# A change to a kernel

A Trainium2 kernel in Tile. Each change is traced through the code before it is run; then its result is given, and at the end why.

## The inputs

From the reference program:

~~~python
D_MODEL = 2048
BATCH = 1
SEQ = 512
DEPTH = 1
HEAD_DIM = 64
Q_BLOCK = 128
RMS_EPS = 1e-6
MASK_VALUE = -1e30
ALIBI_MAX_EXP = 8.0
FOX_HEADS = 7
NSA_HEADS = 8
NSA_KV_GROUPS = 2
NSA_CMP_LEN = 32
NSA_CMP_STRIDE = 16
NSA_SEL_BLOCK = 64
NSA_TOP_N = 16
NSA_WINDOW = 512
NSA_FORCE_SCORE = 1e4
DIL_CONFIGS = ((128, 1), (512, 4), (2048, 16))
DIL_HEADS_PER_GROUP = 3
DIL_HEADS = DIL_HEADS_PER_GROUP * len(DIL_CONFIGS)
DIFF_HEADS = 4
DIFF_QK_DIM = 64
DIFF_V_DIM = 2 * DIFF_QK_DIM
MIX_WIDTH = (FOX_HEADS + NSA_HEADS + DIL_HEADS) * HEAD_DIM + DIFF_HEADS * DIFF_V_DIM
D_FF = ((8 * D_MODEL + 3 * 256 - 1) // (3 * 256)) * 256
NSA_KV = NSA_KV_GROUPS * HEAD_DIM
N_IN = sum(w for _, w in IN_SPLITS)
kernel_name = 'hybrid_parallel_head_decoder'
_drawn_inputs = setup_inputs
def setup_inputs(seed: int = 0) -> dict:
    key = jax.random.key(seed)
    ks = jax.random.split(key, 18)
    D = D_MODEL
    def nrm(k, shape, scale):
        return jax.random.normal(k, shape, jnp.float32) * scale
    return {
        'x': nrm(ks[0], (BATCH, SEQ, D), 1.0),
        'c': nrm(ks[1], (BATCH, D), 1.0),
        'ada_w': nrm(ks[2], (DEPTH, D, 6 * D), 0.5 * D ** -0.5),
        'ada_b': nrm(ks[3], (DEPTH, 6 * D), 0.02),
        'norm_mix_g': 1.0 + nrm(ks[4], (DEPTH, D), 0.02),
        'norm_ffn_g': 1.0 + nrm(ks[5], (DEPTH, D), 0.02),
        'w_in': nrm(ks[6], (DEPTH, D, N_IN), D ** -0.5),
        'fox_f_bias': 3.0 + nrm(ks[7], (DEPTH, FOX_HEADS), 0.5),
        'nsa_cmp_w1': nrm(ks[8], (DEPTH, 2, NSA_CMP_LEN * HEAD_DIM, HEAD_DIM), (NSA_CMP_LEN * HEAD_DIM) ** -0.5),
        'nsa_cmp_w2': nrm(ks[9], (DEPTH, 2, HEAD_DIM, HEAD_DIM), 1.5 * HEAD_DIM ** -0.5),
        'nsa_cmp_pos': nrm(ks[10], (DEPTH, 2, NSA_CMP_LEN, HEAD_DIM), 0.1),
        'diff_lambda': nrm(ks[11], (DEPTH, 4, DIFF_QK_DIM), 0.1),
        'diff_subln_g': 1.0 + nrm(ks[12], (DEPTH, DIFF_V_DIM), 0.02),
        'w_out': nrm(ks[13], (DEPTH, MIX_WIDTH, D), MIX_WIDTH ** -0.5),
        'ffn_w_gate': nrm(ks[14], (DEPTH, D, D_FF), D ** -0.5),
        'ffn_w_up': nrm(ks[15], (DEPTH, D, D_FF), D ** -0.5),
        'ffn_w_down': nrm(ks[16], (DEPTH, D_FF, D), D_FF ** -0.5),
        'final_norm_g': 1.0 + nrm(ks[17], (D,), 0.02),
    }
def setup_inputs(seed=0):
    import zlib
    import numpy as np
    out = dict(_drawn_inputs(seed))
    spreads = {}
    factors = {'norm_mix_g': 8.0,
     'norm_ffn_g': 8.0,
     'fox_f_bias': 3.723,
     'nsa_cmp_pos': 8.0,
     'diff_lambda': 4.813,
     'diff_subln_g': 42.997,
     'final_norm_g': 8.208}
    for name, (base, spread) in spreads.items():
        noise = np.random.default_rng([zlib.crc32(name.encode()), seed]).standard_normal(out[name].shape)
        drawn = base * np.exp(spread * noise) if base else spread * noise
        out[name] = __import__('jax').numpy.asarray(drawn.astype(out[name].dtype))
    for name, factor in factors.items():
        out[name] = (out[name] * factor).astype(out[name].dtype)
    return out
~~~

## The kernel

This version passes the check below. Parts that the changes do not touch are left out, as marked.

~~~python
import math
from collections import deque
from contextlib import ExitStack
import numpy as np
import concourse.bass as bass
import concourse.tile as tile
from concourse import mybir
from concourse._compat import with_exitstack
from concourse.masks import make_identity
F32 = mybir.dt.float32
F32R = mybir.dt.float32r
AF = mybir.ActivationFunctionType
OP = mybir.AluOpType
AX = mybir.AxisListType
S, D, DFF, NIN = 512, 2048, 5632, 5919
KT = D // 128
TB = S // 128
HD = 64
# ... lines 19 to 21 left out
FOX_Q, FOX_K, FOX_V, FOX_F = 0, 448, 896, 1344
NSA_Q, CMP_K, GATE = 1351, 1863, 2631
DIL_Q, DIL_K, DIL_V = 2655, 3231, 3807
DIFF_Q, DIFF_K, DIFF_V = 4383, 4895, 5407
NSA_SLOPE = [float(np.float32(2.0 ** (-8.0 * h / 8))) for h in range(1, 9)]
DIL_SLOPE = [float(np.float32(2.0 ** (-8.0 * h / 9))) for h in range(1, 10)]
DIFF_SLOPE = [float(np.float32(2.0 ** (-8.0 * h / 4))) for h in range(1, 5)]
LAM_INIT = 0.8 - 0.6 * math.exp(-0.0)
class Stream:
# ... lines 31 to 33 left out
        self.rb, self.sb = raw_bufs, split_bufs
    def add(self, nk, ncol, parts, views=None, patch=None, use=None, keep=False):
        self.items.append(dict(nk=nk, ncol=ncol, parts=parts, views=views, patch=patch, use=use, keep=keep))
    def load(self, n):
        nc = self.nc
        while self.loaded < min(n, len(self.items)):
            it = self.items[self.loaded]
            raw = self.pool.tile([128, 512], F32, name="wraw", tag="wraw", bufs=self.rb)
            for r0, src in it.get("rows", ()):
                nc.sync.dma_start(raw[r0:r0 + 64], src)
            dst = raw[:, 0:it["nk"] * it["ncol"]].rearrange("p (k c) -> p k c", k=it["nk"])
# ... lines 45 to 91 left out
        self.split_lo(q)
        self.split_hi(p)
class Pump:
    def __init__(self, width):
        self.width, self.waiting, self.active, self.at, self.credit = width, deque(), [], 0, 0.0
        self.n, self.ended = 0, set()
    def add(self, prep, unit):
        self.n += 1
        self.waiting.append((prep, unit, self.n))
        return self.n
    def step(self):
        if self.at >= len(self.active):
            self.at = 0
            if len(self.active) < self.width and self.waiting:
                prep, unit, n = self.waiting.popleft()
                if prep:
                    prep()
                self.active.append((unit, n))
        if not self.active:
            return False
        try:
            self.credit -= next(self.active[self.at][0])
            self.at += 1
        except StopIteration:
            self.ended.add(self.active.pop(self.at)[1])
        return True
    def prepare(self, n):
        for i in range(min(n, len(self.waiting))):
            prep, unit, k = self.waiting[i]
# ... lines 121 to 128 stand in the diff
        while n not in self.ended and self.step():
            pass
# ... lines 131 to 136 stand in the diff
for _i, _ch in enumerate(FFN_CHUNKS):
    FFN_ORDER += [("gu", p) for p in _ch if _i == 0 or p != _ch[0]]
    if _i + 1 < len(FFN_CHUNKS):
        FFN_ORDER.append(("gu", FFN_CHUNKS[_i + 1][0]))
    FFN_ORDER.append(("down", [f for p in _ch for f in (2 * p, 2 * p + 1)], _i + 1 == len(FFN_CHUNKS)))
@with_exitstack
def block_kernel(ctx: ExitStack, tc: tile.TileContext, a, out):
    nc = tc.nc
    w_in, ada_w, ada_b = a["w_in"], a["ada_w"], a["ada_b"]
    x, c = a["x"], a["c"]
    ctx.enter_context(tc.manual_schedule())
    const = ctx.enter_context(tc.tile_pool(name="const", bufs=1))
    dram = ctx.enter_context(tc.tile_pool(name="dram", bufs=1, space=bass.MemoryType.DRAM))
    psum = ctx.enter_context(tc.tile_pool(name="psum", bufs=1, space=bass.MemoryType.PSUM))
    main = ctx.enter_context(tc.tile_pool(name="main", bufs=1))
    ms = Stream(nc, main, 6, 6)
    before_ffn = ctx.enter_context(ExitStack())
    qk_pool = before_ffn.enter_context(tc.tile_pool(name="qk", bufs=1))
    def bank(tag, bufs=1):
        return psum.tile([128, 512], F32, name="ps_" + tag, tag=tag, bufs=bufs)
    def acc_bank():
        return bank("acc", 3)
    def mm(o, l, r, start, stop):
        nc.tensor.matmul(o, l, r, start=start, stop=stop)
# ... lines 161 to 164 left out
    def rows(src, r0, nk, c0, ncol, ld):
        return bass.AP(tensor=src.tensor, offset=src.offset + r0 * ld + c0,
                       ap=[[ld, 128], [128 * ld, nk], [1, ncol]])
# ... lines 168 to 172 left out
    def qk_tile():
        return qk_pool.tile([128, S], F32, name="qk", tag="qk", bufs=QK_BUFS)
# ... lines 175 to 180 left out
    for _ in range(QK_BUFS):
# ... lines 182 to 213 left out
    pb = bank("pt", 2)
# ... lines 215 to 217 left out
    pb = bank("pt", 2)
# ... lines 219 to 239 left out
        pb = bank("pt", 2)
# ... lines 241 to 284 left out
    pb = bank("pt", 2)
# ... lines 286 to 291 left out
    uh = [None] * KT
    ul = [None] * KT
    def u_tiles(k):
        uh[k] = main.tile([128, S], F32R, name="uh", tag="uh", bufs=KT)
        ul[k] = main.tile([128, S], F32R, name="ul", tag="ul", bufs=KT)
# ... lines 297 to 300 left out
        nc.scalar.activation(uh[k], v, AF.Identity, bias=H[:, k:k + 1])
# ... lines 302 to 305 left out
        pb = bank("pv")
# ... lines 307 to 323 left out
        pb = bank("pv")
# ... lines 325 to 334 left out
    mixd = [dram.tile([128, S], F32, name=f"mixd{i}") for i in range(16)]
    cumd = dram.tile([8, S], F32, name="cumd")
    wdd = dram.tile([9, S], F32, name="wdd")
    G2 = {}
    mh, ml = [None] * 16, [None] * 16
    def ada_chunks():
        late = []
        def piece(sec, q, j, box):
            def use(raw):
                if j == 0:
                    box["acc"] = const.tile([128, 512], F32, name="aacc", tag="aacc", bufs=2)
# ... lines 346 to 370 left out
        for sec in (2, 3, 4, 5):
            for q in range(4):
                box = {}
                for j in range(16):
                    yield lambda sec=sec, q=q, j=j, box=box: ms.add(
# ... lines 376 to 380 left out
    def add_ada(n):
        for _ in range(n):
            f = next(ada_more, None)
            if f:
                f()
    def mix_use(k):
        def use(raw):
            mh[k] = main.tile([128, S], F32R, name="uh", tag="uh", bufs=KT)
            ml[k] = main.tile([128, S], F32R, name="ul", tag="ul", bufs=KT)
# ... lines 390 to 396 left out
    def mix_items(k):
        if 7 <= k < 12:
            r = (2 * k - 15, 2 * k - 14)
            ms.add(1, 512, [], use=mix_w.append, keep=True)
# ... lines 401 to 441 stand in the diff
        for chunk in FFN_ORDER:
            if chunk[0] == "gu":
                for k in range(KT):
                    ms.add(1, 512, [(0, 256, rows(a["ffn_w_gate"], 128 * k, 1, 256 * chunk[1], 256, DFF)),
                                    (256, 256, rows(a["ffn_w_up"], 128 * k, 1, 256 * chunk[1], 256, DFF))])
# ... lines 447 to 480 left out
    slot = [0]
# ... lines 482 to 488 left out
    for n, (s, k) in enumerate(order):
        if k in (0, 8):
            banks = start_banks()
        for i in range(7):
            if i in (0, 4):
                hi, lo, _, _ = ms.get()
# ... lines 495 to 514 left out
    att = att_stack.enter_context(tc.tile_pool(name="att", bufs=1))
    cmp_k, cmp_v, slc_k, slc_vT, win_k, win_vT, gfT = part[1]
    nsa_q, fox_q = part[2][0:4], part[2][4:7]
# ... lines 518 to 520 left out
    T0 = att.tile([128, 256], F32, name="T0")
# ... lines 522 to 524 left out
    T1 = att.tile([128, 128], F32, name="T1")
    iota(T1, [[32, 128]], 0, -32)
    keep(T1, [[-1, 128]], 0, 1, NEG)
    T2 = att.tile([128, 128], F32, name="T2")
# ... lines 529 to 531 left out
        nc.vector.tensor_scalar(T2[b, b], T1[b, b], 4.0, None, op0=OP.mult)
# ... lines 533 to 544 left out
    def att_tile(tag, bufs, shape=(128, 512)):
        return att.tile(list(shape), F32, name="at_" + tag, tag=tag, bufs=bufs)
    def v_tile():
        return att_tile("v", 8)
    def b_tile():
# ... lines 550 to 588 stand in the diff
            pb = bank("pt", 2)
            for j in range(n // 128):
                nc.tensor.transpose(pb[:, 128 * j:128 * j + 128], ps[i][:, 128 * j:128 * j + 128], ident)
# ... lines 592 to 624 stand in the diff
            if not done:
                done.append(1)
                f()
        return g
    G = att_tile("G", 1, (128, TB, 24))
    cq8 = att_tile("cq8", 1, (128, TB, 7))
    def gates():
        pb = bank("pt", 2)
        for i in range(TB):
# ... lines 634 to 640 stand in the diff
        e = att_tile("fz", 4, (128, TB, 7))
# ... lines 642 to 652 left out
        p = att_tile("fz", 4, (128, TB, 7))
        nc.vector.tensor_scalar(p, y2, 1.0 / 17, None, op0=OP.mult)
        for q in (15, 13, 11, 9, 7, 5, 3):
            nc.vector.scalar_tensor_tensor(p, p, 1.0 / q, y2, op0=OP.add, op1=OP.mult)
# ... lines 657 to 682 stand in the diff
    w1t = [[v_tile() for _ in range(2)] for _ in range(2)]
    tk2 = [v_tile() for _ in range(2)]
    w2t = att_tile("w2t", 1, (128, 64))
    w2d = att_tile("w2d", 1, (64, 128))
# ... lines 687 to 696 left out
    def compress():
        pb = bank("pt", 2)
        nc.tensor.transpose(pb[:, 0:32], cp, ident[0:32, 0:32])
        pos = att_tile("pos", 1, (128, 32))
        nc.vector.tensor_copy(pos, pb[:, 0:32])
        for s, src in enumerate((cmp_k, cmp_v)):
            for g in range(2):
# ... lines 704 to 716 stand in the diff
                   pos[:, 16 * s + j:16 * s + j + 1], j == 0, j == 15)
        xg = att_tile("xg", 3, (128, 64))
        th = att_tile("xg", 3, (128, 64))
        pc = att_tile("pc", 1, (128, 1))
# ... lines 721 to 728 left out
        g4 = att_tile("g4", 1, (128, 2, 4, 32))
        nc.vector.memset(g4, 0.0)
# ... lines 731 to 737 stand in the diff
        pb = bank("sc", 2)
# ... lines 739 to 748 stand in the diff
            for r in range(4):
# ... lines 750 to 755 left out
            p = att_tile("vt", 2)
            nc.vector.tensor_tensor(p, pb, bt.rearrange("p i a c -> p (i a c)"), OP.add)
            p3 = p.rearrange("p (r c) -> p r c", c=32)
            m = att_tile("cst", 6, (128, 16))
            nc.vector.tensor_reduce(m, p3, axis=AX.X, op=OP.max)
            nc.vector.tensor_tensor(p3, p3, m[:, :, None].to_broadcast([128, 16, 32]), OP.subtract)
# ... lines 762 to 768 stand in the diff
            nc.vector.tensor_reduce(z, p3, axis=AX.X, op=OP.add)
            nc.vector.reciprocal(z, z)
            z4 = z.rearrange("p (i a) -> p i a", i=TB)
# ... lines 772 to 784 stand in the diff
    pump.add(None, turn(win_vT, win_v))
    compressed = pump.add(None, compress())
    cmp_end = pump.add(None, cmp_attention(compressed))
    def alibi(slopes, T):
        tiles = []
        def prep():
            for sl in slopes:
                t = b_tile()
                n = T.shape[-1]
                nc.gpsimd.tensor_scalar(t[:, 0:n], T, sl, None, op0=OP.mult)
                tiles.append(t)
        return tiles, prep_once(prep)
    def nsa_pair(t):
        tiles, prep = alibi([NSA_SLOPE[t], NSA_SLOPE[4 + t]], T8)
        pv = {}
        for i in range(TB):
# ... lines 801 to 809 stand in the diff
                           False, True)
# ... lines 811 to 888 stand in the diff
            pb = bank("pt", 2)
            for b in range(TB):
                nc.tensor.transpose(pb[0:3, 128 * b:128 * b + 128], src[:, 3 * g:3 * g + 3, b], ident)
            if g == 0:
                return pb[0:3], lambda t: t[0:3]
# ... lines 894 to 930 stand in the diff
            st = att_tile("st", 8, (128, 12))
            ps = []
# ... lines 933 to 973 stand in the diff
                jk = att_tile("jk", 1, (128, 128))
                nc.scalar.activation(jk, o[:, 128 * i:128 * i + 128], AF.Square, accum_out=ss[:, i:i + 1])
            rstd_of(ss, 128)
# ... lines 977 to 991 stand in the diff
    def weights_still(bk, rh, rl, ntile, done, ratio, want=None):
        k = 0
        while k < KT:
            if want:
                want(k)
            hi, lo, nk, ncol = ms.get()
            for kk in range(nk):
                for n in range(ntile):
                    b = slice(ncol * kk + 128 * n, ncol * kk + 128 * n + 128)
                    mm3(bk[n], hi[:, b], lo[:, b], rh[k], rl[k], k == 0, k == KT - 1)
                    if n == 0 and kk == 0:
                        ms.ahead()
                    if k == KT - 1:
                        done(n, bk[n])
                    pump.run(0.65 * ratio)
                k += 1
    def data_still(bk, lh, ll, ks, done, ratio):
        for n_, k in enumerate(ks):
            hi, lo, _, _ = ms.get()
            for t in range(TB):
                b = slice(128 * t, 128 * t + 128)
                mm3(bk[t], lh[k][:, b], ll[k][:, b], hi, lo, n_ == 0, n_ == len(ks) - 1)
                if t == 0:
                    ms.ahead()
# ... lines 1016 to 1105 stand in the diff
            if i not in mraw and (diff_end[i] in pump.ended or k >= 12 + i) and (i < 2 or i - 2 in mraw and mraw[i - 2] is None):
                pump.until(diff_end[i])
                t = att_tile("c", 2)
                nc.gpsimd.dma_start(t, mixd[12 + i])
                mraw[i] = (t, k)
            if mraw.get(i) and (k >= mraw[i][1] + 4 or k >= 12 + i - 2):
# ... lines 1112 to 1118 stand in the diff
    ffn = ctx.enter_context(tc.tile_pool(name="ffn", bufs=1))
    nat = ffn.tile([128, TB, D], F32, name="nat")
# ... lines 1121 to 1140 left out
    def out_done(d0):
        def done(n, pb):
            d = d0 + n
            nc.vector.scalar_tensor_tensor(hT[d], pb, G1[:, d:d + 1], hT[d], op0=OP.mult, op1=OP.add)
            if d == 0:
                nc.scalar.activation(sacc, hT[d], AF.Square)
            else:
                sq = ffn.tile([128, S], F32, name="tmp", tag="tmp", bufs=4)
                nc.scalar.activation(sq, hT[d], AF.Square)
                nc.vector.tensor_tensor(sacc, sacc, sq, OP.add)
# ... lines 1151 to 1153 left out
    for d0, nd in OUT_GROUPS[1:]:
        weights_still(next_four(), mh, ml, nd, out_done(d0), 0)
    pb = spare[0]()
# ... lines 1157 to 1163 left out
        pb = spare[0]()
# ... lines 1165 to 1174 left out
        def done(n, pb):
            if n < 2:
                return
            i = n - 2
            s = ffn.tile([128, S], F32, name="tmp", tag="tmp", bufs=4)
            nc.scalar.activation(s, bk[i], AF.Silu)
            nc.vector.tensor_tensor(s, s, pb, OP.mult)
            h = hid_pool[0].tile([128, S], F32R, name="hh", tag="hh", bufs=10)
            l = hid_pool[0].tile([128, S], F32R, name="hl", tag="hl", bufs=10)
            nc.scalar.copy(h, s)
            nc.vector.tensor_tensor(l, s, h.bitcast(F32), OP.subtract)
            hid[2 * p + i] = (h, l)
# ... lines 1187 to 1190 left out
        def done(t, pb):
            cs = slice(512 * dc, 512 * dc + 512)
            s = ffn.tile([128, S], F32, name="tmp", tag="tmp", bufs=4)
            nc.vector.tensor_tensor(s, pb, g2b[:, cs], OP.mult)
            nc.vector.tensor_tensor(nat[:, t, cs], nat[:, t, cs], s, OP.add)
            if last:
                j = ffn.tile([128, S], F32, name="tmp", tag="tmp", bufs=4)
                nc.scalar.activation(j, nat[:, t, cs], AF.Square, accum_out=fss[:, t, dc:dc + 1])
                nc.vector.tensor_tensor(nat[:, t, cs], nat[:, t, cs], gfb[:, cs], OP.mult)
                if dc == 3:
                    r = frs[:, t:t + 1]
                    nc.vector.tensor_reduce(r, fss[:, t, :], axis=AX.X, op=OP.add)
                    rstd_of(r, D)
                    for q in range(2):
                        c2 = slice(1024 * q, 1024 * q + 1024)
                        if q:
                            nc.scalar.activation(nat[:, t, c2], nat[:, t, c2], AF.Copy, scale=r)
                        else:
                            nc.vector.tensor_scalar(nat[:, t, c2], nat[:, t, c2], r, None, op0=OP.mult)
                        nc.sync.dma_start(out[0, 128 * t:128 * t + 128, c2], nat[:, t, c2])
        return done
    for step in FFN_ORDER:
        if step[0] == "gu":
            bk = next_four()
            done = gu_done(step[1], bk)
            if hid_pool[0] is None:
                kept = []
                weights_still(bk, uh, ul, 4, lambda n, pb: kept.append((n, pb)), 0.5)
                pump.drain()
# ... lines 1220 to 1246 left out
~~~

## The check

Each version is built for the chip and then run in the instruction-level simulator with its race detector on. The run must end, and the outputs must be finite and agree with the reference within bounds. A version can fail by a data race, a semaphore race, a deadlock, NaN or inf, wrong values, a read of memory that it has not written, or a refusal by the build. The simulator fills memory that was never written with NaN and refuses most reads of bytes that still belong to an earlier tile. Tile gives a tile its slot at its first write; tiles of one tag take their slots in the order in which the code first writes them, while other ready work may be reordered; a deadlock over slots is found when the kernel is built.

## Change 1, to the kernel above

~~~diff
--- before.py
+++ after.py
@@ -121,8 +121,8 @@
             if prep:
                 prep()
                 self.waiting[i] = (None, unit, k)
-    def run(self, us):
-        self.credit = min(self.credit + us, 3.0)
+    def run(self, steps):
+        self.credit = min(self.credit + steps, 2.0)
         while self.credit > 0 and self.step():
             pass
     def until(self, n):
@@ -131,6 +131,14 @@
     def drain(self):
         while self.step():
             pass
+FOX_DIL = [("f0", "f1"), ("f2", "f3"), ("f4", "f5"), ("f6", "d2"), ("d0", "d1"), ("d3", "d4"), ("d6", "d7"), ("d5", "d8")]
+def _cols(which, head):
+    base = {"qf": FOX_Q, "kf": FOX_K, "vf": FOX_V, "qd": DIL_Q, "kd": DIL_K, "vd": DIL_V}[which + head[0]]
+    return (HD, base + HD * int(head[1]))
+PROJ = [([("k", 0), ("k", 1), ("k", 2)], [(384, FOX_K)]), ([("v", 0), ("v", 1), ("v", 2)], [(384, FOX_V)])]
+PROJ += [([("q", p), ("k", p), ("v", p)], [_cols(w, h) for w in "qkv" for h in FOX_DIL[p]]) for p in range(3, 8)]
+PROJ += [([("q", 8 + h), ("k", 8 + h), ("v", 8 + h)],
+          [(128, DIFF_Q + 128 * h), (128, DIFF_K + 128 * h), (128, DIFF_V + 128 * h)]) for h in range(4)]
 OUT_GROUPS = [(0, 3), (3, 3), (6, 3), (9, 3), (12, 4)]
 FFN_CHUNKS = [range(4 * i, min(4 * i + 4, DFF // 256)) for i in range(6)]
 FFN_ORDER = []
@@ -401,41 +409,22 @@
             ms.items[-1]["rows"] = [(64 * i, wdd[h:h + 1, :].to_broadcast([64, S])) for i, h in enumerate(r) if h >= 0]
         ms.add(1, 512, [(0, 512, mixd[k][:, None, :])], use=mix_use(k))
     def main_items():
-        def win(nk, parts):
-            w = sum(n for n, _ in parts)
-            for k in range(0, KT, nk):
+        n = 0
+        for names, cols in PROJ:
+            for k in range(KT):
                 c0, ps = 0, []
-                for n, c in parts:
-                    ps.append((c0, n, rows(w_in, 128 * k, nk, c, n, NIN)))
-                    c0 += n
-                ms.add(nk, w, ps)
-                add_ada(1)
-        win(2, [(256, FOX_K)])
-        win(2, [(128, FOX_K + 256), (64, FOX_Q + 384), (64, FOX_K + 384)])
-        win(2, [(256, FOX_V)])
-        win(2, [(192, FOX_V + 256), (64, DIL_V)])
-        win(2, [(256, DIL_V + 64)])
-        win(2, [(256, DIL_V + 320)])
-        for g in range(3):
-            win(2, [(128, DIL_Q + 192 * g), (128, DIL_K + 192 * g)])
-        win(2, [(64, DIL_Q + 128), (64, DIL_K + 128), (64, DIL_Q + 320), (64, DIL_K + 320)])
-        win(4, [(64, DIL_Q + 512), (64, DIL_K + 512)])
-        win(2, [(256, DIFF_V)])
-        win(2, [(256, DIFF_V + 256)])
-        for h in range(3):
-            win(2, [(128, DIFF_Q + 128 * h), (128, DIFF_K + 128 * h)])
-        h, n = 3, 0
-        for k in range(0, KT, 2):
-            ms.add(2, 256, [(0, 128, rows(w_in, 128 * k, 2, DIFF_Q + 384, 128, NIN)),
-                            (128, 128, rows(w_in, 128 * k, 2, DIFF_K + 384, 128, NIN))])
-            add_ada(1)
-            while n < k - 10:
-                mix_items(n)
-                n += 1
+                for w, c in cols:
+                    ps.append((c0, w, rows(w_in, 128 * k, 1, c, w, NIN)))
+                    c0 += w
+                ms.add(1, 384, ps)
+                add_ada(k % 8 < 6)
+                while names is PROJ[-1][0] and n < k - 5:
+                    mix_items(n)
+                    n += 1
         for d0, nd in OUT_GROUPS:
             for k in range(KT):
                 ms.add(1, 128 * nd, [(0, 128 * nd, rows(a["w_out"], 128 * k, 1, 128 * d0, 128 * nd, D))])
-                while d0 == 0 and n < min(12, 2 * k + 6):
+                while d0 == 0 and n < min(12, k + 11):
                     mix_items(n)
                     n += 1
                 add_ada(1)
@@ -550,39 +539,37 @@
         return att_tile("b", 4)
     def stage_tile():
         return att_tile("stage", 2)
-    pump = Pump(3)
-    def unit(subs, pv, cols, start=True, stop=True, weight=None, extra=None, fin=None, stat=None,
-             after=None):
+    pump = Pump(4)
+    def unit(subs, pv, cols, start=True, stop=True, weight=None, extra=None, fin=None, save=(), after=None):
         while after is not None and after not in pump.ended:
-            yield 0
-        ns = len(subs)
+            yield 0.25
         st = att_tile("st", 8, (128, 12))
-        mx, zz = (st[:, 0:ns], st[:, 4:4 + ns]) if stat is None else stat
         ps = []
-        cost = 0
         for i, sb in enumerate(subs):
             pb = bank("sc", 2)
             n = sb["n"]
-            mm(pb[:, 0:n], sb["q"], sb["k"], True, True)
+            mm(pb[:, 0:n], sb["q"](), sb["k"](), True, True)
             p = att_tile("p", 4)
             nc.vector.tensor_tensor_reduce(p[:, 0:n], pb[:, 0:n], sb["bias"](), 1.0, -3e38, OP.add, OP.max,
-                                           accum_out=mx[:, i:i + 1])
+                                           accum_out=st[:, i:i + 1])
             ps.append(p)
-            cost += max(0.11, n * 1.7e-3)
-        nc.vector.tensor_scalar(st[:, 2:2 + ns], mx, -0.125, None, op0=OP.mult)
+        nc.vector.tensor_scalar(st[:, 2:4], st[:, 0:2], -0.125, None, op0=OP.mult)
+        pump.prepare(2)
+        yield 1
         for i, sb in enumerate(subs):
             n = sb["n"]
             nc.scalar.activation(ps[i][:, 0:n], ps[i][:, 0:n], AF.Exp, bias=st[:, 2 + i:3 + i], scale=0.125,
-                                 accum_out=zz[:, i:i + 1])
-        pump.prepare(2)
-        yield cost
-        nc.vector.reciprocal(st[:, 6:6 + ns], zz)
+                                 accum_out=st[:, 4 + i:5 + i])
+        nc.vector.reciprocal(st[:, 6:8], st[:, 4:6])
         if weight is not None:
-            nc.vector.tensor_tensor(st[:, 6:6 + ns], st[:, 6:6 + ns], weight, OP.mult)
+            nc.vector.tensor_tensor(st[:, 6:8], st[:, 6:8], weight, OP.mult)
         for i, sb in enumerate(subs):
             n = sb["n"]
             nc.vector.tensor_scalar(ps[i][:, 0:n], ps[i][:, 0:n], st[:, 6 + i:7 + i], None, op0=OP.mult)
-        yield 0
+        for i, h, b in save:
+            nc.gpsimd.tensor_copy(dmx[:, h, b:b + 1], st[:, i:i + 1])
+            nc.gpsimd.tensor_copy(dzz[:, h, b:b + 1], st[:, 4 + i:5 + i])
+        yield 1
         pts = []
         for i, sb in enumerate(subs):
             n = sb["n"]
@@ -592,33 +579,35 @@
             pt = att_tile("pT", 4)
             (nc.vector.tensor_copy if i and n > 128 else nc.scalar.copy)(pt[:, 0:n], pb[:, 0:n])
             pts.append(pt)
-        yield 0.11 * ns * (subs[0]["n"] // 128)
+        yield 1
         if "o" not in pv:
             pv["o"] = bank("pv")
         o = pv["o"]
-        nb = subs[0]["n"] // 128
-        for j in range(nb):
+        for j in range(max(sb["n"] for sb in subs) // 128):
             for i, sb in enumerate(subs):
-                h = sb["half"]
-                mm(o[64 * h:64 * h + 64, cols], sb["v"][j], pts[i][:, 128 * j:128 * j + 128],
-                   start and j == 0, stop and j == nb - 1)
+                h, nb = sb["half"], sb["n"] // 128
+                if j < nb:
+                    mm(o[64 * h:64 * h + 64, cols], sb["v"](j), pts[i][:, 128 * j:128 * j + 128],
+                       start and j == 0, stop and j == nb - 1)
         if extra:
             extra(o)
         if fin:
             fin(o)
-        yield 0.16 * nb * ns
-    def store_heads(o, heads, view=None):
+        yield 1
+    def store_heads(o, heads):
         sg = stage_tile()
-        if view is None:
-            hs = [h for h, _ in heads]
-            r = slice(64 * min(hs), 64 * max(hs) + 64)
-            nc.scalar.copy(sg[r], o[r])
+        if all(g == 0 for _, _, g in heads):
+            nc.scalar.copy(sg, o)
         else:
-            for h, _ in heads:
+            for h, _, g in heads:
                 r = slice(64 * h, 64 * h + 64)
-                nc.scalar.copy(sg[r].rearrange("p (m r) -> p r m", r=view), o[r].rearrange("p (r m) -> p r m", r=view))
-        for h, m in heads:
-            nc.gpsimd.dma_start(mixd[m // 2][64 * (m % 2):64 * (m % 2) + 64, :], sg[64 * h:64 * h + 64, :])
+                if g == 0:
+                    nc.scalar.copy(sg[r], o[r])
+                else:
+                    nc.scalar.copy(sg[r].rearrange("p (m r) -> p r m", r=PERM[g]),
+                                   o[r].rearrange("p (r m) -> p r m", r=PERM[g]))
+        for h, m, _ in heads:
+            nc.scalar.dma_start(mixd[m // 2][64 * (m % 2):64 * (m % 2) + 64, :], sg[64 * h:64 * h + 64, :])
     def prep_once(f):
         done = []
         def g():
@@ -634,7 +623,7 @@
             nc.tensor.transpose(pb[:, 32 * i:32 * i + 32], gfT[0:32, 128 * i:128 * i + 128], ident[0:32, 0:32])
         gf = att_tile("gf", 1, (128, TB, 32))
         nc.vector.tensor_copy(gf, pb[:, 0:128].rearrange("p (i c) -> p i c", i=TB))
-        yield 0.3
+        yield 1
         nc.scalar.activation(G, gf[:, :, 0:24], AF.Exp, scale=-1.0)
         z = att_tile("fz", 4, (128, TB, 7))
         nc.vector.tensor_tensor(z, gf[:, :, 24:31], fb[:, None, :].to_broadcast([128, TB, 7]), OP.add)
@@ -657,26 +646,26 @@
         nc.vector.scalar_tensor_tensor(p, p, 1.0, y, op0=OP.add, op1=OP.mult)
         nc.vector.tensor_scalar(z, z, 0.0, None, op0=OP.min)
         nc.vector.scalar_tensor_tensor(z, p, -2.0, z, op0=OP.mult, op1=OP.add)
-        yield 0
+        yield 1
         pb = bank("pt", 2)
         for i in range(TB):
             for j in range(i + 1):
                 mm(pb[:, 8 * i:8 * i + 7], triu if j == i else ones, z[:, j, :], j == 0, j == i)
         nc.vector.tensor_scalar(cq8, pb[:, 0:32].rearrange("p (i c) -> p i c", i=TB)[:, :, 0:7], 8.0, None, op0=OP.mult)
-        yield 1.6
+        yield 1
         pb = bank("pt", 2)
         for i in range(TB):
             nc.tensor.transpose(pb[0:7, 128 * i:128 * i + 128], cq8[:, i, :], ident)
         cr = stage_tile()
         nc.vector.tensor_scalar(cr[0:7], pb[0:7], -1.0, None, op0=OP.mult)
         nc.gpsimd.dma_start(cumd[0:7, :], cr[0:7])
-        yield 0.4
+        yield 1
     def turn(src, dst):
         pb = bank("pt", 2)
         for j in range(TB):
             nc.tensor.transpose(pb[:, 128 * j:128 * j + 128], src[:, 128 * j:128 * j + 128], ident)
         nc.vector.tensor_copy(dst, pb)
-        yield 0.44
+        yield 1
     vc4 = att_tile("vc4", 1, (128, 2, 64))
     kcT = att_tile("kcT", 1, (128, 2, 32))
     pTc = att_tile("pTc", 1, (128, 2, 512))
@@ -704,13 +693,13 @@
                 for r in range(2):
                     eng = nc.scalar.copy if r else nc.vector.tensor_copy
                     eng(tk2[s][64 * r:64 * r + 64, 256 * g:256 * g + 256], src[64 * g:64 * g + 64, r:S:2])
-        yield 0.1
+        yield 1
         pb = bank("sc", 2)
         for j in range(16):
             for s in range(2):
                 rhs = tk2[s].rearrange("p (g i) -> p g i", g=2)[:, :, j:j + 241:8]
                 mm(pb[64 * s:64 * s + 64, 0:62], w1t[s][j // 8][:, 64 * (j % 8):64 * (j % 8) + 64], rhs, j == 0, j == 15)
-        yield 2.5
+        yield 1
         for j in range(16):
             for s in range(2):
                 mm(pb[64 * s:64 * s + 64, 64:65], w1t[s][j // 8][:, 64 * (j % 8):64 * (j % 8) + 64],
@@ -731,7 +720,7 @@
         src = xg[64:128, 0:62].rearrange("p (g c) -> p g c", g=2)
         for r in range(4):
             nc.vector.tensor_copy(g4[64:128, :, r, 0:31], src)
-        yield 2.5
+        yield 1
         pb = bank("sc", 2)
         mm(pb[:, 0:62], w2d, xg[0:64, 0:62], True, True)
         nc.vector.tensor_copy(kcT[:, :, 0:31], pb[:, 0:62].rearrange("p (g c) -> p g c", g=2))
@@ -739,10 +728,10 @@
         for g in range(2):
             mm(pb[:, 64 * g:64 * g + 64], g4[64:128, g].rearrange("p a c -> p (a c)"), w2t[64:128, :], True, True)
         nc.vector.tensor_copy(vc4, pb[:, 0:128].rearrange("p (g d) -> p g d", g=2))
-        yield 0.5
+        yield 1
     def cmp_attention(after):
         while after not in pump.ended:
-            yield 0
+            yield 0.25
         pcs, sts = [], []
         for g in range(2):
             bt = b_tile().rearrange("p (i a c) -> p i a c", i=TB, a=4)
@@ -762,7 +751,7 @@
             nc.scalar.activation(p, p, AF.Exp, scale=0.125)
             pcs.append(p)
             sts.append(m)
-            yield 1.7
+            yield 1
         for g in range(2):
             p3 = pcs[g].rearrange("p (r c) -> p r c", c=32)
             z = att_tile("cst", 6, (128, 16))
@@ -772,13 +761,13 @@
             nc.vector.tensor_tensor(z4, z4, rv[:, :, None].to_broadcast([128, TB, 4]), OP.mult)
             nc.vector.tensor_tensor(z4, z4, G[:, :, 12 * g:12 * g + 12:3], OP.mult)
             nc.vector.tensor_tensor(p3, p3, z[:, :, None].to_broadcast([128, 16, 32]), OP.mult)
-            yield 0
+            yield 1
         for g in range(2):
             pb = bank("pt", 2)
             for i in range(TB):
                 nc.tensor.transpose(pb[:, 128 * i:128 * i + 128], pcs[g][:, 128 * i:128 * i + 128], ident)
             nc.scalar.copy(pTc[:, g, :], pb)
-            yield 0.44
+            yield 1
     slc_v, win_v = v_tile(), v_tile()
     pump.add(None, gates())
     pump.add(None, turn(slc_vT, slc_v))
@@ -801,9 +790,10 @@
             for b, (kT, v) in enumerate(((slc_k, slc_v), (win_k, win_v))):
                 n = 128 * (i + 1)
                 cols = slice(128 * i, 128 * i + 128)
-                subs = [dict(q=nsa_q[t][64 * s:64 * s + 64, cols], k=kT[64 * s:64 * s + 64, 0:n], n=n, half=s,
+                subs = [dict(q=lambda s=s, cols=cols: nsa_q[t][64 * s:64 * s + 64, cols], n=n, half=s,
+                             k=lambda s=s, n=n, kT=kT: kT[64 * s:64 * s + 64, 0:n],
                              bias=lambda s=s, i=i: tiles[s][:, 384 - 128 * i:512],
-                             v=[v[:, 128 * j + 64 * s:128 * j + 64 * s + 64] for j in range(i + 1)]) for s in range(2)]
+                             v=lambda j, s=s, v=v: v[:, 128 * j + 64 * s:128 * j + 64 * s + 64]) for s in range(2)]
                 def extra(o, t=t, cols=cols):
                     for s in range(2):
                         mm(o[64 * s:64 * s + 64, cols], vc4[32 * t:32 * t + 32, s, :], pTc[32 * t:32 * t + 32, s, cols],
@@ -811,78 +801,88 @@
                 last = b == 1 and i == TB - 1
                 pump.add(prep, unit(subs, pv, cols, start=b == 0, stop=False, after=cmp_end,
                                     weight=G[:, i, 3 * t + 1 + b:3 * t + 14 + b:12], extra=extra if b else None,
-                                    fin=(lambda o, t=t: store_heads(o, [(0, 7 + t), (1, 11 + t)])) if last else None))
+                                    fin=(lambda o, t=t: store_heads(o, [(0, 7 + t, 0), (1, 11 + t, 0)])) if last else None))
     for t in range(4):
         nsa_pair(t)
     nsa_end = pump.n
-    fv = [None] * TB
-    fk, fs = [None] * 3, [None, None]
-    def fox_units():
-        for pr in range(4):
-            hs = [2 * pr, 2 * pr + 1] if pr < 3 else [6]
-            pv = {}
-            C = []
-            for i in range(TB):
-                n = 128 * (i + 1)
-                cols = slice(128 * i, 128 * i + 128)
-                bs = []
-                def prep(hs=hs, C=C, bs=bs, i=i, n=n):
-                    if not C:
-                        for h in hs:
-                            t = att_tile("c", 2)
-                            nc.gpsimd.dma_start(t, cumd[h:h + 1, :].to_broadcast([128, S]))
-                            C.append(t)
-                    for s, h in enumerate(hs):
+    pd = {(w, p): dram.tile([128, S], F32, name=f"pd_{w}{p}") for w in "qkv" for p in range(12)}
+    PERM = (None, 4, 16)
+    def order_of(p, half):
+        if p >= 8 or FOX_DIL[p][half][0] == "f":
+            return 0
+        return int(FOX_DIL[p][half][1]) // 3
+    def permuted(eng, dst, src, g):
+        if g == 0:
+            eng(dst, src)
+        else:
+            eng(dst.rearrange("p (r m) -> p r m", r=PERM[g]), src.rearrange("p (m r) -> p r m", r=PERM[g]))
+    def keep_tile(key, pb):
+        t = qk_tile()
+        g = [order_of(key[1], s) for s in range(2)]
+        if g[0] == g[1]:
+            permuted(nc.scalar.copy, t, pb, g[0])
+        else:
+            for s in range(2):
+                r = slice(64 * s, 64 * s + 64)
+                permuted(nc.scalar.copy, t[r], pb[r], g[s])
+        nc.scalar.dma_start(pd[key], t)
+    dmx = att_tile("dmx", 1, (128, 9, TB))
+    dzz = att_tile("dzz", 1, (128, 9, TB))
+    def fetch(p, box):
+        def prep():
+            for w in "qkv":
+                box[w] = qk_tile()
+                nc.sync.dma_start(box[w], pd[w, p])
+        return prep_once(prep)
+    def turn_box(box):
+        box["vn"] = v_tile()
+        yield from turn(box["v"], box["vn"])
+    def add_pair(p):
+        box, pv = {}, {}
+        pump.add(fetch(p, box), turn_box(box))
+        heads = [(h[0], int(h[1])) for h in FOX_DIL[p]]
+        C = [None, None]
+        for i in range(TB):
+            cols = slice(128 * i, 128 * i + 128)
+            subs, bs, save = [], [None, None], []
+            def prep(i=i, bs=bs):
+                for s, (kind, h) in enumerate(heads):
+                    if kind == "f":
+                        if C[s] is None:
+                            C[s] = att_tile("c", 2)
+                            nc.sync.dma_start(C[s], cumd[h:h + 1, :].to_broadcast([128, S]))
+                        n = 128 * (i + 1)
                         t = b_tile()
                         nc.gpsimd.tensor_scalar(t[:, 0:n], C[s][:, 0:n], cq8[:, i, h:h + 1], None, op0=OP.add)
                         nc.gpsimd.tensor_tensor(t[:, n - 128:n], t[:, n - 128:n], tri, OP.add)
-                        bs.append(t)
-                subs = []
-                for s, h in enumerate(hs):
-                    r = slice(64 * s, 64 * s + 64)
-                    q, k = (fox_q[pr], fk[pr]) if pr < 3 else fs
-                    subs.append(dict(q=q[r, cols], k=k[r, 0:n], n=n, half=s, bias=lambda s=s, bs=bs, n=n: bs[s][:, 0:n],
-                                     v=[fv[pr][:, 128 * j + 64 * s:128 * j + 64 * s + 64] for j in range(i + 1)]))
-                fin = (lambda o, hs=hs: store_heads(o, [(s, h) for s, h in enumerate(hs)])) if i == TB - 1 else None
-                pump.add(prep_once(prep), unit(subs, pv, cols, fin=fin))
-        return pump.n
-    dmx = att_tile("dmx", 1, (128, 9, TB))
-    dzz = att_tile("dzz", 1, (128, 9, TB))
-    dv = [None] * 4
-    dqk = [None] * 3
-    dx = [None] * 3
-    def dil_v(h, blk):
-        if h == 0:
-            return fv[3][:, 128 * blk + 64:128 * blk + 128]
-        t, c = divmod(h - 1, 2)
-        return dv[t][:, 128 * blk + 64 * c:128 * blk + 64 * c + 64]
-    def dil_units(g):
-        T = (T0, T1, T2)[g]
-        q01, k01 = dqk[g]
-        q2, k2 = dx[g]
-        for hs in ((0, 1), (2,)):
-            tiles, prep = alibi([DIL_SLOPE[3 * g + j] for j in hs], T)
-            pv = {}
-            for b in range(TB):
-                cols = slice(128 * b, 128 * b + 128)
-                k0 = max(0, b - 1) if g == 0 else b
-                n = 128 * (b + 1 - k0)
-                w = T.shape[-1]
-                subs = []
-                for s, j in enumerate(hs):
-                    r = slice(64 * s, 64 * s + 64)
-                    q, k = (q01, k01) if len(hs) == 2 else (q2, k2)
-                    subs.append(dict(q=q[r, cols], k=k[r, 128 * k0:128 * b + 128], n=n, half=s,
-                                     bias=lambda s=s, n=n, tiles=tiles, w=w: tiles[s][:, w - n:w],
-                                     v=[dil_v(3 * g + j, jj) for jj in range(k0, b + 1)]))
-                h0 = 3 * g + hs[0]
-                view = (None, 4, 16)[g]
-                fin = None
-                if b == TB - 1:
-                    fin = lambda o, h0=h0, hs=hs, view=view: store_heads(
-                        o, [(s, 15 + h0 + s) for s in range(len(hs))], view)
-                pump.add(prep, unit(subs, pv, cols, fin=fin,
-                                    stat=(dmx[:, h0:h0 + len(hs), b], dzz[:, h0:h0 + len(hs), b])))
+                        bs[s] = t
+                    else:
+                        if C[s] is None:
+                            T = (T0, T1, T2)[h // 3]
+                            C[s] = b_tile()
+                            nc.gpsimd.tensor_scalar(C[s][:, 0:T.shape[-1]], T, DIL_SLOPE[h], None, op0=OP.mult)
+                        bs[s] = C[s]
+            for s, (kind, h) in enumerate(heads):
+                r = slice(64 * s, 64 * s + 64)
+                if kind == "f":
+                    k0, c0 = 0, 0
+                elif h < 3:
+                    k0 = max(0, i - 1)
+                    c0 = 128 * (1 - (i - k0))
+                else:
+                    k0, c0 = i, 0
+                n = 128 * (i + 1 - k0)
+                subs.append(dict(q=lambda r=r, cols=cols: box["q"][r, cols],
+                                 k=lambda r=r, a=128 * k0, b=128 * (i + 1): box["k"][r, a:b], n=n, half=s,
+                                 bias=lambda s=s, bs=bs, c0=c0, n=n: bs[s][:, c0:c0 + n],
+                                 v=lambda j, s=s, k0=k0: box["vn"][:, 128 * (k0 + j) + 64 * s:128 * (k0 + j) + 64 * s + 64]))
+                if kind == "d":
+                    save.append((s, h, i))
+            fin = None
+            if i == TB - 1:
+                fin = lambda o: store_heads(o, [(s, h if k == "f" else 15 + h, order_of(p, s))
+                                                for s, (k, h) in enumerate(heads)])
+            pump.add(prep_once(prep), unit(subs, pv, cols, fin=fin, save=save))
         return pump.n
     def dil_weights():
         def turned(src, g):
@@ -894,37 +894,35 @@
             r = (None, 4, 16)[g]
             return pb[0:3].rearrange("p (r m) -> p r m", r=r), lambda t: t[0:3].rearrange("p (m r) -> p r m", r=r)
         for _ in range(3):
-            yield 0
+            yield 1
         rm = []
         for g in range(3):
             pb, f = turned(dmx, g)
             t = qk_tile()
             nc.vector.tensor_copy(f(t), pb)
             rm.append(t)
-            yield 0.44
+            yield 1
         top = qk_tile()
         nc.vector.tensor_tensor(top[0:3], rm[0][0:3], rm[1][0:3], OP.max)
         nc.vector.tensor_tensor(top[0:3], top[0:3], rm[2][0:3], OP.max)
         for g in range(3):
             nc.vector.tensor_tensor(rm[g][0:3], rm[g][0:3], top[0:3], OP.subtract)
             nc.scalar.activation(rm[g][0:3], rm[g][0:3], AF.Exp, scale=0.125)
-        yield 0
+        yield 1
         for g in range(3):
             pb, f = turned(dzz, g)
             nc.vector.tensor_tensor(f(rm[g]), pb, f(rm[g]), OP.mult)
-            yield 0.44
+            yield 1
         nc.vector.tensor_tensor(top[0:3], rm[0][0:3], rm[1][0:3], OP.add)
         nc.vector.tensor_tensor(top[0:3], top[0:3], rm[2][0:3], OP.add)
         nc.vector.reciprocal(top[0:3], top[0:3])
         for g in range(3):
             nc.vector.tensor_tensor(rm[g][0:3], rm[g][0:3], top[0:3], OP.mult)
             nc.gpsimd.dma_start(wdd[3 * g:3 * g + 3, :], rm[g][0:3])
-    xv = [None] * TB
-    dq = [None] * 4
-    dk = [None] * 4
     def diff_units(h):
         tiles, prep = alibi([DIFF_SLOPE[h]], T8)
-        pv = {}
+        pv, box = {}, {}
+        pump.add(fetch(8 + h, box), turn_box(box))
         def one(i):
             n = 128 * (i + 1)
             cols = slice(128 * i, 128 * i + 128)
@@ -933,41 +931,41 @@
             for s in range(2):
                 r = slice(64 * s, 64 * s + 64)
                 pb = bank("sc", 2)
-                mm(pb[:, 0:n], dq[h][r, cols], dk[h][r, 0:n], True, True)
+                mm(pb[:, 0:n], box["q"][r, cols], box["k"][r, 0:n], True, True)
                 p = att_tile("p", 4)
                 nc.vector.tensor_tensor_reduce(p[:, 0:n], pb[:, 0:n], tiles[0][:, 384 - 128 * i:512], 1.0, -3e38, OP.add,
                                                OP.max, accum_out=st[:, s:s + 1])
                 ps.append(p)
             nc.vector.tensor_scalar(st[:, 2:4], st[:, 0:2], -0.125, None, op0=OP.mult)
+            pump.prepare(2)
+            yield 1
             for s in range(2):
                 nc.scalar.activation(ps[s][:, 0:n], ps[s][:, 0:n], AF.Exp, bias=st[:, 2 + s:3 + s], scale=0.125,
                                      accum_out=st[:, 4 + s:5 + s])
-            pump.prepare(2)
-            yield 3.4e-3 * n
             nc.vector.reciprocal(st[:, 6:8], st[:, 4:6])
             nc.vector.tensor_tensor(st[:, 7:8], st[:, 7:8], nlam, OP.mult)
             p = ps[0][:, 0:n]
             nc.vector.tensor_scalar(p, p, st[:, 6:7], None, op0=OP.mult)
             nc.vector.scalar_tensor_tensor(p, ps[1][:, 0:n], st[:, 7:8], p, op0=OP.mult, op1=OP.add)
-            yield 0
+            yield 1
             pb = bank("pt", 2)
             for j in range(i + 1):
                 nc.tensor.transpose(pb[:, 128 * j:128 * j + 128], p[:, 128 * j:128 * j + 128], ident)
             pt = att_tile("pT", 4)
             nc.scalar.copy(pt[:, 0:n], pb[:, 0:n])
-            yield 0.11 * (i + 1)
+            yield 1
             if "o" not in pv:
                 pv["o"] = bank("pv")
             o = pv["o"]
             for j in range(i + 1):
-                mm(o[:, cols], pt[:, 128 * j:128 * j + 128], xv[h][:, 128 * j:128 * j + 128], j == 0, j == i)
+                mm(o[:, cols], pt[:, 128 * j:128 * j + 128], box["vn"][:, 128 * j:128 * j + 128], j == 0, j == i)
             if i == TB - 1:
                 pv["s"] = stage_tile()
                 nc.scalar.copy(pv["s"], o)
-            yield 0.22 * (i + 1)
+            yield 1
         def norm():
             while "s" not in pv:
-                yield 0
+                yield 0.25
             o = pv["s"]
             ss = att_tile("oss", 2, (128, TB))
             for i in range(TB):
@@ -977,15 +975,15 @@
             for i in range(TB):
                 oi = o[:, 128 * i:128 * i + 128]
                 nc.vector.tensor_scalar(oi, oi, ss[:, i:i + 1], None, op0=OP.mult)
-            yield 0
-            yield 0
+            yield 1
+            yield 1
             pb = bank("pt", 2)
             for i in range(TB):
                 nc.tensor.transpose(pb[:, 128 * i:128 * i + 128], o[:, 128 * i:128 * i + 128], ident)
             sg = stage_tile()
             nc.scalar.activation(sg, pb, AF.Copy, scale=gsub)
-            nc.gpsimd.dma_start(mixd[12 + h], sg)
-            yield 0.44
+            nc.scalar.dma_start(mixd[12 + h], sg)
+            yield 1
         for i in range(TB):
             pump.add(prep, one(i))
         return pump.add(None, norm())
@@ -1016,90 +1014,23 @@
                 if n_ == len(ks) - 1:
                     done(t, bk[t])
                 pump.run(0.65 * ratio)
-    RATIO = 0.7
-    def proj(ntile, done):
-        weights_still([acc_bank() for _ in range(ntile)], uh, ul, ntile, done, RATIO)
-    def keep_in(lst, i0, until=0):
-        def done(n, pb):
-            if n == 0 and until:
-                pump.until(until)
-            lst[i0 + n] = qk_tile()
-            nc.scalar.copy(lst[i0 + n], pb)
-        return done
-    def halves(pairs, g=None):
-        def done(n, pb):
-            pairs[n][:] = [qk_tile(), qk_tile()]
-            for s in range(2):
-                permuted(nc.vector.tensor_copy, pairs[n][s][0:64], pb[64 * s:64 * s + 64], 0 if g is None else g[n])
-        return done
-    PERM = (None, 4, 16)
-    def permuted(eng, dst, src, g):
-        if g == 0:
-            eng(dst, src)
-        else:
-            eng(dst.rearrange("p (r m) -> p r m", r=PERM[g]), src.rearrange("p (m r) -> p r m", r=PERM[g]))
-    def values(lst, i0, gs=None, until=0):
-        def done(n, pb):
-            if n == 0 and until:
-                pump.until(until)
-            vt = att_tile("vt", 2)
-            g = gs[n] if gs else (0, 0)
-            if g[0] == g[1]:
-                permuted(nc.scalar.copy, vt, pb, g[0])
-            else:
-                for s in range(2):
-                    permuted(nc.scalar.copy, vt[64 * s:64 * s + 64], pb[64 * s:64 * s + 64], g[s])
-            lst[i0 + n] = v_tile()
-            turned.append(pump.add(None, turn(vt, lst[i0 + n])))
-            if len(turned) > 1:
-                pump.until(turned[-2])
-        return done
-    turned = []
-    def fk_done(n, pb):
-        if n == 0:
-            keep_in(fk, 2)(0, pb)
-        else:
-            halves([None, fs])(1, pb)
-    proj(2, keep_in(fk, 0, until=cmp_end))
-    proj(2, fk_done)
-    proj(2, values(fv, 0))
-    proj(2, values(fv, 2))
-    fox_end = fox_units()
-    proj(2, values(dv, 0, [(0, 0), (1, 1)], until=nsa_end))
-    proj(2, values(dv, 2, [(1, 2), (2, 2)]))
-    def dqk_done(g):
-        def done(n, pb):
-            if n == 0:
-                dqk[g] = []
-            t = qk_tile()
-            permuted(nc.scalar.copy, t, pb, g)
-            dqk[g].append(t)
-        return done
-    proj(2, dqk_done(0))
-    pump.until(fox_end)
-    proj(2, dqk_done(1))
-    proj(2, dqk_done(2))
-    for g in range(3):
-        dx[g] = [None, None]
-    proj(2, halves([dx[0], dx[1]], (0, 1)))
-    dil_end = [dil_units(0), dil_units(1)]
-    proj(1, halves([dx[2]], (2,)))
-    dil_end.append(dil_units(2))
-    dilw = pump.add(None, dil_weights())
-    proj(2, values(xv, 0, until=dil_end[0]))
-    proj(2, values(xv, 2))
+    RATIO = 1.0
+    for p in range(3):
+        nc.scalar.dma_start(pd["q", p], fox_q[p])
     diff_end = [0] * 4
-    for h in range(4):
-        def diff_done(n, pb, h=h):
-            if n == 0:
-                pump.until(dil_end[min(h, 2)])
-            t = qk_tile()
-            nc.scalar.copy(t, pb)
-            (dk if n else dq)[h] = t
-        if h == 2:
+    for g, (keys, _) in enumerate(PROJ):
+        weights_still([acc_bank() for _ in range(3)], uh, ul, 3, lambda n, pb: keep_tile(keys[n], pb), RATIO)
+        if g == 1:
+            for p in range(3):
+                add_pair(p)
+        elif 2 <= g < 7:
+            add_pair(g + 1)
+            if g == 6:
+                dilw = pump.add(None, dil_weights())
+        elif g >= 7:
+            diff_end[g - 7] = diff_units(g - 7)
+        if g == 9:
             pump.until(dilw)
-        proj(2, diff_done)
-        diff_end[h] = diff_units(h)
     mraw = {}
     def mix_late(k):
         for i in range(4):
@@ -1112,7 +1043,7 @@
                 mix_use(12 + i)(mraw[i][0])
                 mraw[i] = None
     held = []
-    weights_still([acc_bank() for _ in range(3)], mh, ml, 3, lambda n, pb: held.append(pb), 0.9, want=mix_late)
+    weights_still([acc_bank() for _ in range(3)], mh, ml, 3, lambda n, pb: held.append(pb), 1.3, want=mix_late)
     pump.drain()
     if DBG: DBG(nc, mixd=mixd, wdd=wdd)
     before_ffn.close()
~~~

### Trace

1. The hunks in order.
 - `Pump.run` caps credit at 2.0.
 - New `FOX_DIL`, `_cols` and `PROJ` tables.
 - `main_items` streams 384-column items, one k tile each, and moves the mix items.
 - `Pump(4)`; `unit` takes callables for q, k and v, always two subs, and gpsimd `save` copies to `dmx`/`dzz`.
 - `store_heads` permutes per head and stores on the scalar queue.
 - Yields become 1 or 0.25.
 - `pd` DRAM tiles, `keep_tile`, `fetch`, `turn_box` and `add_pair` replace resident Q/K/V (tags qk, v, b, c).
 - `diff_units` reads from `box`.
 - The projection loop uses three acc banks per group; `RATIO` and the last ratio change.

2. Projection columns. For p=3, `_cols` yields q f6, q d2, k f6, k d2, v f6, v d2, each 64 wide. Tiles n=0,1,2 are therefore q, k, v with f6 on partitions 0-63 and d2 on 64-127, as `names` says. Groups 0 and 1 take 384 columns of FOX_K and FOX_V, which are heads 0-5 in pairs. Diff groups take three blocks of 128. A raw tile is 512 wide, so 384 fits, and `ntile`=3 slices columns 0-384. `add_ada(k % 8 < 6)` gives 12 per group, 132 over 11 groups. The old list gives 15·8+4+8=132, so the ada supply is unchanged.

3. PSUM. acc 3 + pt 2 + sc 2 + pv 1 make eight banks. A group uses all three acc banks; the next group waits for the three `nc.scalar.copy` evacuations, emitted at k=15. That costs time only.

4. Who writes `pd`? q0-q2 come from `nc.scalar.dma_start(pd["q", p], fox_q[p])` before the loop; k0-k2 in group 0; v0-v2 in group 1; then `add_pair(0..2)`. Group 2 fills q3, k3, v3 and calls `add_pair(3)`, up to group 6 and `add_pair(7)`; group 7+h fills 8+h before `diff_units(h)`. Each fetch is emitted after its writes, and Tile tracks the dram tiles. The Trainium skill's DMA page says a dependent DMA needs the first one's completion semaphore; Tile generates that wait.

5. `box`. `fetch` is the prep of `turn_box`, which is queued ahead of the pair's units. `vn` is assigned at its first step, while a unit reads it at its fourth. It is set in time.

6. Mixed widths, pair (f6,d2). At i=0 both n are 128, with c0=128 for d2 in the 256-wide T0. At i=1, n=256 for both and c0=0. At i=3, n is 512 for f6 and 256 for d2 with k0=2; `j < nb` skips j=2,3 for d2, and `start`/`stop` use that sub's nb. The old slice `w-n:w` gives the same columns. For heads 3-8, T is 128 wide, c0=0 and k0=i. Halves write different quadrants of pv, so one start leaves the other half's bits alone, by the Trainium skill's PSUM page. All eight pairs have two heads, so `st[:, 2:4]`, `4:6` and `6:8` are fully written.

7. Permutation. `keep_tile` permutes each half of q, k and v by `order_of`; `store_heads` undoes it per half with `PERM[g]`. f halves get 0. Agreement holds for (f6,d2), (d0,d1), (d3,d4), (d6,d7), and for (d5,d8) with g=1 and 2.

8. `dmx`/`dzz`: `save` copies `st[:, i]` and `st[:, 4+i]` for each dilated head and block, SBUF to SBUF on gpsimd, which is legal. Pair 7's last unit emits its save at its second step; `dil_weights` is activated a round later and yields three times before reading. All nine heads are written first.

9. b tiles, four slots. For (f6,d2), prepared at u0: f6_0, d2, f6_1, f6_2. f6_3 is prepared at u1's step and takes f6_0's slot, read already. d2 is last read by u3, and the next pair's u0 is prepared after that read. Fox pairs: u0's step prepares u1 and u2, replacing tiles already read. c tiles: two per fox pair; the next pair's DMA waits on gpsimd reads emitted earlier. No cycle.

10. p tiles, four slots, two per unit. Can width 4 overfill them? Staggered units are fine: round 3 issues A3 (last read of A's p) before C1. The exception is the end of `cmp_attention`: u1, u2 and u3 wait on `cmp_end` and then run step 1 in succession. u3's two p writes want u1's slots, whose readers (exp, the vector scale, the PE transposes) are emitted later. With width 3 only two units waited there. Does this close a cycle? Nothing u1's steps 2 and 3 need depends on u3's p: the exp, `reciprocal` and scale use `st` and u1's p, and the transposes use pt banks. sc is held only by u3's two score matmuls, and u1 needs no sc. Since other ready work may be reordered past the waiting first write, u1 proceeds and releases its slots. If the order on the vector queue were held strictly as written, u1's scale would sit behind u3's `tensor_tensor_reduce`, and that would be a cycle. The printed `tc.manual_schedule()` makes this the open risk.

11. pT, four slots, in the same burst: u3's copies wait for u1's step-4 matmuls, which sit on PE behind u3's transposes; those only need pt banks freed by u2's copies. That drains.

12. qk slots. Live at most: six NSA tiles or four from `dil_weights`, two pairs at three, and three kept tiles on their way to DRAM. QK_BUFS is left out; `part[1]` and `part[2]` unpack 14 tiles, although their allocation is left out too. v: eight at setup, then one per pair after `compress` frees its own.

13. Mix items. mix 0 follows item k=6 of the last group, mix 7 follows k=13; `pump.until(dilw)` runs before that group begins, so `wdd` and the fox, NSA and dilated `mixd` rows are emitted. Diff rows keep `pump.until(diff_end[i])`. The uh slot of mix n is freed by PE at k=n of the same group, which is ahead of its use.

14. Weighing. Data, indices, banks and order of emission agree. The riskiest new access is u3's p write after `cmp_attention` ends; it closes if u1's ready work may pass it. On that the forecast is a pass, with a slot deadlock as the main alternative.

Verdict before the run: it passes the check (chance of passing: 60 in 100).

### Result

The version deadlocked.

~~~text
DeadlockException: Deadlock detected!
Tile at_b_3713 (needed by I-3714, InstTensorScalarPtr from kernel.py::783) is waiting for a slot of tag 'b' of pool 'att' (bufs=4); all of that tag's slots are held by at_b_2439, at_b_2441, at_b_3069, at_b_3071.
Tile at_p_2740 (needed by I-2741, InstCustomDveAnt from kernel.py::553) is waiting for a slot of tag 'p' of pool 'att' (bufs=4); all of that tag's slots are held by at_p_2702, at_p_2706, at_p_2715, at_p_2719.
Tile wraw_2765 (needed by I-2766, InstDMACopy from kernel.py::46) is waiting for a slot of tag 'wraw' (without tag= or offset=, a tile's tag is its name) of pool 'main' (bufs=6); all of that tag's slots are held by wraw_2651, wraw_2653, wraw_2674, wraw_2695, wraw_2731, wraw_2733.
Tile ps_sc_2802 (needed by I-2803, InstMatmult from kernel.py::168) is waiting for a slot of tag 'sc' of pool 'psum' (bufs=2); all of that tag's slots are held by ps_sc_2738, ps_sc_2742.
If the tiles on a line above must be live at the same time, raise bufs= for their tag or give some of them another tag.
  line 1174, in kernel: with tile.TileContext(nc) as tc:
~~~

## Trying a fix

Step 10: `at_p_2740` is the third waiting NSA unit's first p tile; `at_p_2702` to `at_p_2719` belong to the first two. Their releases are emitted behind it. `Pump(4)` admitted three blocked units. A repair can allow one start per round; gating admission keeps four slots and width 4.

~~~diff
--- before.py
+++ after.py
@@ -95,7 +95,8 @@
     def __init__(self, width):
         self.width, self.waiting, self.active, self.at, self.credit = width, deque(), [], 0, 0.0
-        self.n, self.ended = 0, set()
-    def add(self, prep, unit):
+        self.n, self.ended, self.gate = 0, {None}, {}
+    def add(self, prep, unit, after=None):
         self.n += 1
+        self.gate[self.n] = after
         self.waiting.append((prep, unit, self.n))
         return self.n
@@ -103,5 +104,5 @@
         if self.at >= len(self.active):
             self.at = 0
-            if len(self.active) < self.width and self.waiting:
+            if len(self.active) < self.width and self.waiting and self.gate[self.waiting[0][2]] in self.ended:
                 prep, unit, n = self.waiting.popleft()
                 if prep:
@@ -802,5 +803,5 @@
                 pump.add(prep, unit(subs, pv, cols, start=b == 0, stop=False, after=cmp_end,
                                     weight=G[:, i, 3 * t + 1 + b:3 * t + 14 + b:12], extra=extra if b else None,
-                                    fin=(lambda o, t=t: store_heads(o, [(0, 7 + t, 0), (1, 11 + t, 0)])) if last else None))
+                                    fin=(lambda o, t=t: store_heads(o, [(0, 7 + t, 0), (1, 11 + t, 0)])) if last else None), cmp_end)
     for t in range(4):
         nsa_pair(t)
~~~

NSA units now enter only after `cmp_end`, one per round, so a unit's p writes follow the third step of the unit two places earlier. The queue is first in, first out, so a gated head always has its predecessor active or ended. No memory is added. The main risk is a later fault that this one hid: the unprinted `QK_BUFS`, or the mix items moved forward against the `uh` slots. A pass is somewhat more likely than not. Chance of passing: 64 in 100.

The patched version passed the check.

The run confirms that admitting one gated unit per round removes the deadlock with four `p` slots and `Pump(4)`; the patched version was not run on a chip. The patch cures the fault. It gives up starting the second and third NSA units in the round in which `cmp_attention` ends. The loop on `after` stays in `unit` but no longer waits. More `p` slots were another place to mend; whether they fit in SBUF is not printed.

## Why change 1 failed

The rule that decides the case is that under `tc.manual_schedule()` emitted order binds on each engine. A first write that waits for a slot therefore holds back everything emitted after it on its engine, and it deadlocks when the work that would free the slot is among that, or depends on it. The rule is read from that line and from the message. Before the change, `Pump(3)` let only two units wait beside `cmp_attention`, and their four tiles fitted the tag exactly.

On a chip. The build stops while the instructions are being ordered, so no program exists and nothing reaches a chip.

The trace in hindsight. Step 10 went wrong. It found the burst and named the cycle, then closed it with "Since other ready work may be reordered past the waiting first write, u1 proceeds". That leaned on the check's general sentence about reordering, and assumed without support that it also holds under a manual schedule. The printed `ctx.enter_context(tc.manual_schedule())` pointed the other way, and the step even cited it as an open risk.

Its remark that "u1 needs no sc" was also beside the point: once u4 enters, its score matmul stands on PE ahead of u1's transposes and waits for u3's banks. Step 14 repeated the assumption and ranked the cycle as an alternative.

Running `Pump.step` for four rounds from the end of `cmp_attention`, listing vector and PE instructions in emission order, would have shown both blocks. The recount of 132 ada items in step 2 holds.

To carry over. When a change widens a round-robin of generators under `manual_schedule`, count how many can be parked on one gate and released in the same round. Multiply by the tiles each first writes and compare with the tag's slots. Where the product is larger, ask whether every release that could free a slot for the waiting write needs that write, or work that is emitted behind it on its engine, also through another engine's queue: if so, there is a deadlock.
